# A change to a kernel

A Trainium2 kernel in raw Bass. Each change is traced through the code before it is run; then its result is given, and at the end why.

## The inputs

From the reference program:

~~~python
D_MODEL = 1024
BATCH = 1
SEQ = 512
DEPTH = 2
ATT_HEADS = 8
ATT_KV_GROUPS = 2
ATT_HPG = ATT_HEADS // ATT_KV_GROUPS
HEAD_DIM = 64
D_ATT = ATT_HEADS * HEAD_DIM
D_KV = ATT_KV_GROUPS * HEAD_DIM
N_BRANCH = 3
CMP_LEN = 32
CMP_STRIDE = 16
CMP_HIDDEN = 256
SLC_BLOCK = 64
SLC_TOPN = 16
WINDOW = 512
Q_BLOCK = 128
SEL_FORCE = 1.0e4
REL_BUCKETS = 32
REL_MAX_DIST = 128
GMLP_GROUPS = 4
GMLP_GROUP_DIM = 64
D_GMLP = GMLP_GROUPS * GMLP_GROUP_DIM
GMLP_CHUNK = 128
SSM_HEADS = 4
SSM_HEAD_DIM = 64
D_SSM = SSM_HEADS * SSM_HEAD_DIM
SSM_GROUPS = 2
SSM_STATE = 128
SSM_CONV = 4
SSM_CHUNK = 256
D_XBC = D_SSM + 2 * SSM_GROUPS * SSM_STATE
D_MIX = D_ATT + D_GMLP + D_SSM
D_ATT_IN = D_ATT + 6 * D_KV + ATT_HEADS * N_BRANCH
D_GMLP_IN = 2 * D_GMLP
D_SSM_IN = D_SSM + D_XBC + SSM_HEADS
D_IN = D_ATT_IN + D_GMLP_IN + D_SSM_IN
D_FF = 2816
N_SUB = 3
ALPHA = (2 * DEPTH) ** 0.25
BETA = (8 * DEPTH) ** -0.25
LN_EPS = 1e-5
_first_inputs = first_inputs
D_MIX_2 = D_MODEL
def setup_inputs(seed=0):
    out = dict(first_inputs(seed))
    for name, value in second_inputs(seed + 1).items():
        if name != "x":
            out[name + "_2"] = value
    return out
def setup_inputs(seed=0):
    import zlib
    import numpy as np
    out = dict(_drawn_inputs(seed))
    spreads = {}
    factors = {'dn_norm_g_2': 5.558, 'sc_norm_g_2': 3.063, 'norm2_g_2': 2.956, 'final_norm_g_2': 2.863}
    for name, (base, spread) in spreads.items():
        noise = np.random.default_rng([zlib.crc32(name.encode()), seed]).standard_normal(out[name].shape)
        drawn = base * np.exp(spread * noise) if base else spread * noise
        out[name] = __import__('jax').numpy.asarray(drawn.astype(out[name].dtype))
    for name, factor in factors.items():
        out[name] = (out[name] * factor).astype(out[name].dtype)
    return out
~~~

## The kernel

This version passes the check below. Parts that the changes do not touch are left out, as marked.

~~~python
import math
from collections import namedtuple
from contextlib import ExitStack, contextmanager
import numpy as np
import concourse.bass as bass
from concourse import mybir
F32 = mybir.dt.float32
F32R = mybir.dt.float32r
ALU = mybir.AluOpType
ACT = mybir.ActivationFunctionType
AX = mybir.AxisListType
P = 128
T = 512
TT = T // P
D = 1024
DT = D // P
F = 2816
FT = F // P
# ... lines 19 to 22 left out
HEADS, GROUPS, HD = 8, 2, 64
HPG = HEADS // GROUPS
# ... lines 25 to 28 left out
BUCKETS, MAX_DIST = 32, 128
Q_OFF = 0
KC_OFF = HEADS * HD
VW_OFF = KC_OFF + 5 * KV
GATE_OFF = KC_OFF + 6 * KV
GMLP_OFF = GATE_OFF + HEADS * N_BRANCH
# ... lines 35 to 44 left out
DH, DHD, DCONV = 4, 128, 4
# ... lines 46 to 50 left out
def rel_bucket_onehot():
    dist = T - 1 - np.arange(T + P)
    n = np.maximum(dist, 0)
    exact = BUCKETS // 2
    nf = np.maximum(n, 1).astype(np.float32)
    large = exact + (np.log(nf / exact) / math.log(MAX_DIST / exact) * (BUCKETS - exact)).astype(np.int32)
    bucket = np.where(n < exact, n, np.minimum(large, BUCKETS - 1))
    out = np.zeros((BUCKETS + 1, T + P), np.float32)
    seen = dist >= 0
    out[bucket[seen], np.nonzero(seen)[0]] = 1
    out[BUCKETS, ~seen] = 1
    return np.roll(out, 1 - P, axis=1)
# ... lines 63 to 69 left out
        out[:, n, :] = ((i[:, None] // (2 * m) == i[None, :] // (2 * m))
                        & ((i // m) % 2 == 0)[:, None] & ((i // m) % 2 == 1)[None, :])
    return out
class Memory:
    pass
class Ahead:
    def __init__(self, nc, tag, load, slots=2, first=None, count=0):
        self.landed = [nc.alloc_semaphore(f"{tag}_ahead{s}") for s in range(slots)]
        self.load = lambda sp: load(sp, self.landed)
        self.first, self.count = first, count
    def first_high_act(self, act, M):
        act.wait_ge(self.landed[0], self.count)
        high, _, raw = self.first(M)
        return act.copy(high, raw)
    def first_low_dve(self, dve, M):
        high, low, raw = self.first(M)
        return low_part(dve, low, raw, high)
HELD = []
@contextmanager
def stage(nc, name, signals, ahead=None):
    names = signals.split()
    sems = [nc.alloc_semaphore(f"{name}_{s}") for s in names]
    with nc.Block(name) as block:
        yield block, namedtuple("Signals", names)(*sems)
    cleared = sems + (ahead.landed if ahead else [])
    nc.clear_and_free_semaphores(cleared)
    held = [nc.alloc_semaphore(f"{name}_held{sem.num}", num=sem.num) for sem in cleared]
    for sem in HELD:
        nc.release_semaphore(sem)
    HELD[:] = held
def const(nc, value, name):
    return nc.inline_tensor(np.ascontiguousarray(value, np.float32), name=name).ap()
def tensors(nc, memory, prefix):
    return lambda name, *shape: memory.enter_context(nc.sbuf_tensor(prefix + name, [P, *shape], F32))
PITCH = 256
def rounded(nc, memory, prefix):
    return lambda name, *shape: memory.enter_context(nc.sbuf_tensor(prefix + name, [P, *shape], F32R, align_bytes=PITCH))
def product(pe, out, stationary, moving, first, last):
    (sh, sl), (mh, ml) = stationary, moving
    pe.matmul(out, sh, mh, start=first, stop=False, skip_group_check=True)
    pe.matmul(out, sh, ml, start=False, stop=False, skip_group_check=True)
    return pe.matmul(out, sl, mh, start=False, stop=last, skip_group_check=True)
def low_part(dve, low, value, high):
    return dve.tensor_tensor(low, value, high.bitcast(F32), ALU.subtract)
def chain(engine, sem):
    done = [0]
    def link(instruction):
        done[0] += 1
        instruction.then_inc(sem, 1)
        engine.wait_ge(sem, done[0])
# ... lines 120 to 140 stand in the diff
                sp.dma_start(M.xr[:, i, :], I.x[0, i * P:(i + 1) * P, :]).then_inc(S.x_landed, 16)
            for l in range(DEPTH):
# ... lines 143 to 153 stand in the diff
        @block.gpsimd
        def _(pool):
            for n, c in enumerate(order):
                for k in (0, 4):
                    pool.dma_start(ada[:, n, k:k + 4], I.ada_w[0].rearrange("(k p) n -> p k n", p=P)[:, k:k + 4, T * c:T * (c + 1)]
# ... lines 159 to 166 stand in the diff
                for i in range(TT):
                    mm = pe.transpose(M.ps[:, d % 4, i * P:(i + 1) * P], M.xr[:, i, d * P:(d + 1) * P], M.ident[:])
                mm.then_inc(S.turned, 1)
            pe.wait_ge(S.vectors_landed, 16 * 3 * DEPTH)
            for l in range(DEPTH):
                mm = pe.transpose(M.ps[:, 6, P * l:P * l + 120], vectors[0:120, l, :], M.ident[0:120, 0:120])
# ... lines 173 to 266 stand in the diff
                if d > 4:
                    low(d - 1)
            low(DT - 1)
ADA_SIGNALS = " ada0_landed ada1_landed ada_mac ada_partial ada_column mod_chain mod_ready mod_turned mod_copied mod_stored"
ADA_K, ADA_PARTS = 2, 3
class Ada:
    def __init__(self, M, I, columns, finished):
        self.columns, self.finished = columns, finished
        self.M, self.I, self.pieces = M, I, len(columns) * (DT // ADA_K)
    def load(self, queue, S, n):
        l, c = self.columns[n // (DT // ADA_K)]
        k = ADA_K * (n % (DT // ADA_K))
        src = self.I.ada_w[l].rearrange("(k p) n -> p k n", p=P)[:, k:k + ADA_K, T * c:T * (c + 1)]
        queue.dma_start(self.slots[:, n % 2], src).then_inc([S.ada0_landed, S.ada1_landed][n % 2], 16)
    def sum(self, dve, S, n):
        chunk, k = n // (DT // ADA_K), ADA_K * (n % (DT // ADA_K))
        part = self.part[:, chunk % ADA_PARTS, :]
        dve.wait_ge([S.ada0_landed, S.ada1_landed][n % 2], 16 * (n // 2 + 1))
        if k == 0 and chunk >= ADA_PARTS:
            dve.wait_ge(S.ada_column, chunk - ADA_PARTS + 1)
        for j in range(ADA_K):
            if k + j == 0:
                dve.tensor_scalar(part, self.slots[:, n % 2, j, :], self.M.ccol[:, 0:1], None, ALU.mult).then_inc(S.ada_mac, 1)
            else:
                dve.wait_ge(S.ada_mac, ADA_K * n + j)
                dve.scalar_tensor_tensor(out=part, in0=self.slots[:, n % 2, j, :], scalar=self.M.ccol[:, k + j:k + j + 1],
                                         in1=part, op0=ALU.mult, op1=ALU.add).then_inc(S.ada_mac, 1)
    def columns_pe(self, pe, S, chunk):
        l, c = self.columns[chunk]
        pe.wait_ge(S.ada_mac, DT * (chunk + 1))
        for q in range(T // P):
            mm = pe.matmul(self.M.ps[:, 7, 4 * c + q:4 * c + q + 1], self.part[:, chunk % ADA_PARTS, q * P:(q + 1) * P],
                           self.M.ones[:, 0:1], start=True, stop=True)
        mm.then_inc(S.ada_column, 1)
    def places(self):
        at, out = 0, []
        for part, l, s in self.finished:
            out.append((part, l, s, at))
            at += 16 if part == "shift" else 8
        return out, at
    def finish_dve(self, dve, S):
        M = self.M
        link = chain(dve, S.mod_chain)
        dve.wait_ge(S.ada_column, len(self.columns))
        for part, l, s, at in self.places()[0]:
            shift, scale, gate = (M.ps[:, 7, 24 * s + 8 * w:24 * s + 8 * (w + 1)] for w in range(3))
            bias = [M.columns[:, l, 24 * s + 8 * w:24 * s + 8 * (w + 1)] for w in range(3)]
            first, second = M.mod[:, at:at + 8], M.mod[:, at + 8:at + 16]
            if part == "shift":
                pl, psub = (l, s - 1) if s else (l - 1, 2)
                g = M.columns[:, pl, 72 + 8 * psub:80 + 8 * psub]
                b = M.columns[:, pl, 96 + 8 * psub:104 + 8 * psub]
# ... lines 319 to 327 left out
        dve.sem_inc(S.mod_ready, 1)
    def turn_pe(self, pe, S):
        n = self.places()[1]
        pe.wait_ge(S.mod_ready, 1)
        pe.transpose(self.M.ps[0:n, 6, 0:P], self.M.mod[:, 0:n], self.M.ident[:]).then_inc(S.mod_turned, 1)
# ... lines 333 to 336 left out
    def store(self, sp, S):
        sp.wait_ge(S.mod_copied, 1)
        for part, l, s, at in self.places()[0]:
            w, n = (slice(0, 2), 16) if part == "shift" else (slice(2, 3), 8)
# ... lines 341 to 344 left out
DOWN_SIGNALS = (" gate_landed vec_landed rows_scaled rows_high rows_split down_done "
                "y_ready z_ready mean_ready square_ready shifted var_ready root_ready rstd_ready value_ready h_ready turned h_high "
                "h_low x_chain out_landed next_high next_low")
CARRY_SIGNALS = " carry_high carry_low"
HALF = DT // 2
def half_tile(M, part, i, h):
    return part[:, HALF * h:HALF * (h + 1), i * P:(i + 1) * P]
def half_bank(M, i, h):
    return M.ps[:, 2 * i + h, :].rearrange("p (d n) -> p d n", n=P)
def carry_high(act, S, M):
    act.copy(half_tile(M, M.h_high, TT - 1, 1), half_bank(M, TT - 1, 1)).then_inc(S.carry_high, 1)
def carry_low(dve, S, M):
    i = TT - 2
    low_part(dve, half_tile(M, M.h_low, i, 1), half_bank(M, i, 1), half_tile(M, M.h_high, i, 1)).then_inc(S.carry_low, 1)
    dve.wait_ge(S.carry_high, 1)
    i = TT - 1
    low_part(dve, half_tile(M, M.h_low, i, 1), half_bank(M, i, 1), half_tile(M, M.h_high, i, 1)).then_inc(S.carry_low, 1)
class Down:
    SLOTS = 4
    def __init__(self, nc, memory, tag, M, I, boundary, w_down, raw, rows_high, rows_low, following, gate=None, gate_there=False, extra=0):
        sb = tensors(nc, memory, tag + "_")
        self.following, self.gate_there, self.extra = following, gate_there, extra
        self.nc, self.M, self.I, self.boundary = nc, M, I, boundary
# ... lines 368 to 376 left out
    def load_vectors(self, sp, S, gate_free=False):
        M, I, b = self.M, self.I, self.boundary
        if gate_free:
            sp.wait_ge(S.residual, 3 * TT)
        row = lambda ap: ap.partition_broadcast(P)
        if b.kind in ("ln", "ln_rms") and not self.gate_there:
            sp.dma_start(self.gate[:], row(M.mod_dram[b.layer, b.sub, 2])).then_inc(S.gate_landed, 16)
# ... lines 384 to 390 left out
        for vec, src in zip(self.vec, sources):
            sp.dma_start(vec[:], row(src)).then_inc(S.vec_landed, 16)
# ... lines 393 to 411 left out
    def low_dve(self, dve, S, f):
        return low_part(dve, self.low[f % self.SLOTS], self.raw[f % self.raws], self.high[f % self.SLOTS])
    def products(self, pe, i, f, act_parts, columns=range(2)):
# ... lines 415 to 417 left out
        for c in columns:
# ... lines 419 to 441 left out
    def turn_pe(self, pe, S, i):
        if self.boundary.kind == "final":
            return
        pe.wait_ge(S.h_ready, i + 1)
        for d in range(DT):
            if i == TT - 1 and d == HALF:
                mm.then_inc(S.turned, 1)
                pe.wait_ge(S.h_ready, i + 2)
# ... lines 450 to 452 left out
    def square_act(self, act, S, i, column, bias=None):
        M = self.M
# ... lines 455 to 460 left out
        M = self.M
# ... lines 462 to 468 left out
        M, kind = self.M, self.boundary.kind
# ... lines 470 to 490 left out
        M = self.M
# ... lines 492 to 503 left out
    def high_norm(self, act, S, i):
        M = self.M
        act.wait_ge(S.turned, i + 1)
        if i == TT - 1:
            act.copy(half_tile(M, M.h_high, i, 0), half_bank(M, i, 0)).then_inc(S.h_high, 1)
        else:
            act.copy(M.h_high[:, :, i * P:(i + 1) * P], M.ps[:, 2 * i:2 * i + 2, :].rearrange("p c (d n) -> p (c d) n", n=P)
                     ).then_inc(S.h_high, 1)
    def low_norm(self, dve, S, i):
        M = self.M
        tokens = slice(i * P, (i + 1) * P)
        dve.wait_ge(S.h_high, i + 1)
        if i >= TT - 2:
            return low_part(dve, half_tile(M, M.h_low, i, 0), half_bank(M, i, 0), half_tile(M, M.h_high, i, 0)).then_inc(S.h_low, 1)
        low_part(dve, M.h_low[:, :, tokens], M.ps[:, 2 * i:2 * i + 2, :].rearrange("p c (d n) -> p (c d) n", n=P),
                 M.h_high[:, :, tokens]).then_inc(S.h_low, 1)
# ... lines 520 to 535 left out
        M = self.M
# ... lines 537 to 551 left out
    def norm_dve(self, dve, S):
        M, kind = self.M, self.boundary.kind
# ... lines 554 to 559 left out
        for i in range(TT):
# ... lines 561 to 584 left out
            for cols in [slice(0, D)] if i < TT - 1 else [slice(c * T, (c + 1) * T) for c in range(2)]:
                if kind == "ln":
                    dve.scalar_tensor_tensor(out=ht[:, cols], in0=ht[:, cols], scalar=rstd, in1=self.vec[1][:, cols], op0=ALU.mult,
                                             op1=ALU.add).then_inc(S.h_ready, 1)
                else:
                    dve.scalar_tensor_tensor(out=ht[:, cols], in0=x[:, cols], scalar=rstd, in1=self.vec[0][:, cols], op0=ALU.mult,
                                             op1=ALU.mult).then_inc(S.h_ready, 1)
# ... lines 592 to 595 left out
    def twice_dve(self, dve, S):
        M = self.M
        def value(i):
            self.rstd_dve(dve, S, 8 + i, M.rstd[:, TT + i:TT + i + 1], 2 * i + 1)
            for cols in [slice(0, D)] if i < TT - 1 else [slice(c * T, (c + 1) * T) for c in range(2)]:
                dve.scalar_tensor_tensor(out=self.ht[:, i, cols], in0=M.xr[:, i, cols], scalar=M.rstd[:, TT + i:TT + i + 1],
                                         in1=self.vec[2][:, cols], op0=ALU.mult, op1=ALU.mult).then_inc(S.h_ready, 1)
# ... lines 603 to 622 left out
    def store_sp(self, sp, S):
        for i in range(TT - 1):
            sp.wait_ge(S.h_ready, i + 1)
            sp.dma_start(self.boundary.out[0, i * P:(i + 1) * P, :], self.ht[:, i, :]).then_inc(S.out_landed, 16)
        for c in range(2):
            cols = slice(c * T, (c + 1) * T)
            sp.wait_ge(S.h_ready, TT + c)
# ... lines 630 to 632 left out
class Residual:
    def __init__(self, nc, memory, tag, M, I, layer, sub):
        sb = tensors(nc, memory, tag + "_")
        self.M, self.I, self.layer, self.sub = M, I, layer, sub
# ... lines 637 to 641 left out
        x, M = self.M.xr[:, i, :], self.M
# ... lines 643 to 658 left out
def ffn(nc, M, I, tag, w_gate, w_up, w_down, boundary, mine, ahead=None, ada=None, residual=None, hid=None, carried=True):
    signals = ("wide_high wide_split projected silu_done hidden_done "
               "first_high first_split rows0_landed rows1_landed rows2_landed")
    signals += DOWN_SIGNALS + CARRY_SIGNALS + (ADA_SIGNALS if ada else "") + (RESIDUAL_SIGNALS if residual else "")
    with ExitStack() as memory, stage(nc, tag, signals, mine) as (block, S):
        sb, sr = tensors(nc, memory, tag + "_"), rounded(nc, memory, tag + "_")
        kept = hid is not None
        hid = hid if kept else sb("hid", FT, T)
# ... lines 667 to 670 left out
        res = Residual(nc, memory, tag, M, I, *residual) if residual else None
        down = Down(nc, memory, tag, M, I, boundary, w_down, [rows[:, s, :] for s in range(3)], row_slots(w_high), row_slots(w_low),
                    ahead, res.g if res else None)
        down.rows_landed = [S.rows0_landed, S.rows1_landed, S.rows2_landed]
        down.ht = hid[:, 0:2 * TT, :].rearrange("p (i c) n -> p i (c n)", i=TT)
        done_first = 1 if carried else 0
        if ada:
            ada.slots = rows[:, 0:2].rearrange("p s (k n) -> p s k n", k=ADA_K)
            ada.part = sb("ada_part", ADA_PARTS, T)
        landed = mine.landed
        view = lambda w, s: w[:, s].rearrange("p (w k n) -> p w k n", w=2, k=DT)
        @block.sync
        def _(sp):
# ... lines 684 to 691 left out
            if ada:
                ada.store(sp, S)
# ... lines 694 to 703 left out
        if ada:
            @block.gpsimd
            def _(pool):
                for n in range(ada.pieces):
                    if n >= 2:
                        pool.wait_ge(S.ada_mac, ADA_K * (n - 1))
                    ada.load(pool, S, n)
        ada_last = FT - 7
        ada_at = [f * ada.pieces // ada_last for f in range(ada_last + 1)] if ada else None
        ada_chunks = lambda f: [c for c in range(len(ada.columns)) if ada_at[f - 1] < 4 * (c + 1) <= ada_at[f]]
        @block.tensor
        def _(pe):
            for f in range(FT):
# ... lines 717 to 719 left out
                if ada and 1 <= f - 2 <= ada_last:
                    for c in ada_chunks(f - 2):
                        ada.columns_pe(pe, S, c)
                if f >= 2:
                    pe.wait_ge(S.hidden_done, f - 1)
                if f == 0:
                    for k in range(DT):
# ... lines 727 to 730 left out
                        for which in range(2):
                            w = (ffn_first(M)[0][:, which], ffn_first(M)[1][:, which]) if k == 0 else (high[:, which, k], low[:, which, k])
                            mm = product(pe, bank(which), w, (M.h_high[:, k, :], M.h_low[:, k, :]), k == 0, k == DT - 1)
                else:
                    pe.wait_ge(S.wide_split, f)
                    for which in range(2):
                        for k in range(DT):
                            mm = product(pe, bank(which), (high[:, which, k], low[:, which, k]),
                                         (M.h_high[:, k, :], M.h_low[:, k, :]), k == 0, k == DT - 1)
                mm.then_inc(S.projected, 1)
                if ada and f == ada_last + 3:
                    ada.turn_pe(pe, S)
# ... lines 743 to 754 left out
        @block.scalar
        def _(act):
# ... lines 757 to 766 left out
            def split_rows(f):
# ... lines 768 to 772 left out
                act.copy(hid_high[:, f % 4], hid[:, f, :]).then_inc(S.rows_high, 1)
# ... lines 774 to 792 left out
        @block.vector
        def _(dve):
            def split(f):
                dve.wait_ge(S.wide_high, f)
                low_part(dve, w_low[:, f % 2], M.raw[:, f % 2], w_high[:, f % 2]).then_inc(S.wide_split, 1)
            def hidden(f):
# ... lines 799 to 801 left out
                dve.tensor_tensor(hid[:, f, :], sil[:, f % 2, :], M.ps[:, 2 * (f % 2) + 1, :], ALU.mult).then_inc(S.hidden_done, 1)
            def low_rows(f):
# ... lines 804 to 807 left out
                low_part(dve, hid_low[:, f % 4], hid[:, f, :], hid_high[:, f % 4]).then_inc(S.rows_split, 1)
            def ada_pieces(f):
                if ada and 1 <= f <= ada_last:
                    for n in range(ada_at[f - 1], ada_at[f]):
                        ada.sum(dve, S, n)
# ... lines 813 to 815 left out
            for k in range(1, DT):
# ... lines 817 to 819 left out
                low_part(dve, view(w_low, 0)[:, :, k], M.raw[:, 0].rearrange("p (w k n) -> p w k n", w=2, k=DT)[:, :, k],
                         view(w_high, 0)[:, :, k]).then_inc(S.first_split, 1)
            split(1)
            for f in range(2, FT):
# ... lines 824 to 828 left out
                if ada and f == ada_last + 3:
                    ada.finish_dve(dve, S)
                if ada and f == ada_last + 5:
                    ada.copy_dve(dve, S)
# ... lines 833 to 848 left out
    for cols, src in pieces[c]:
# ... lines 850 to 854 left out
class Chunks:
    WIDTH = 256
    def __init__(self, nc, memory, tag, M, pieces, landed):
        self.M, self.pieces, self.landed = M, pieces, landed
        self.raw = M.raw[:].rearrange("p s (k n) -> p s k n", k=DT)
        self.high, self.low = (rounded(nc, memory, tag + "_")(name, 2, DT, self.WIDTH) for name in ("w_high", "w_low"))
# ... lines 861 to 874 left out
        cols = slice(0, self.width[0])
# ... lines 876 to 879 left out
    def first_low(self, dve, S):
        cols = slice(0, self.width[0])
        for k in range(1, DT):
# ... lines 883 to 885 left out
            low_part(dve, self.low[:, 0, k, cols], self.raw[:, 0, k, cols], self.high[:, 0, k, cols]).then_inc(S.first_split, 1)
    def round_high(self, act, S, c):
        act.wait_ge(self.landed[c % 2], self.landings[c])
        cols = slice(0, self.width[c])
        act.copy(self.high[:, c % 2, :, cols], self.raw[:, c % 2, :, cols]).then_inc(S.w_high, 1)
    def round_low(self, dve, S, c):
        dve.wait_ge(S.w_high, c)
        cols = slice(0, self.width[c])
        low_part(dve, self.low[:, c % 2, :, cols], self.raw[:, c % 2, :, cols], self.high[:, c % 2, :, cols]).then_inc(S.w_split, 1)
    def parts(self, c, k, cols):
        return self.high[:, c % 2, k, cols], self.low[:, c % 2, k, cols]
def project(nc, M, I, tag, chunks, tiles, others=(), mine=None, ahead=None, dve_steps=None, act_steps=None, residual=None, pe_steps=None,
# ... lines 898 to 904 left out
    with ExitStack() as memory, stage(nc, tag, signals, mine) as (block, S):
        W = Chunks(nc, memory, tag, M, chunks, mine.landed)
        done = {"act": S.act_evacuated, "dve": S.dve_evacuated}
        res = Residual(nc, memory, tag, M, I, *residual) if residual else None
        @block.sync
        def _(sp):
            W.load_all(sp, S, 2, ahead)
        @block.gpsimd
        def _(pool):
            with nc.allow_non_contiguous_dma(reason="small vectors as columns"):
# ... lines 915 to 925 left out
        @block.tensor
        def _(pe):
            for n, (c, cols, i, _, _) in enumerate(tiles):
# ... lines 929 to 934 left out
                for k in range(DT):
# ... lines 936 to 940 left out
                    if i is None:
                        mm = product(pe, M.ps[0:cols.stop - cols.start, n % banks, :], w, (M.h_high[:, k, :], M.h_low[:, k, :]), k == 0, k == DT - 1)
# ... lines 943 to 993 left out
    cols = lambda a, n: slice(a, a + n)
# ... lines 995 to 1075 left out
def mixer1_attend(nc, M, A, I, l, mine, ahead):
# ... lines 1077 to 1089 left out
    with ExitStack() as memory, stage(nc, f"attn_{l}", signals, mine) as (block, S):
        sb = tensors(nc, memory, f"attn_{l}_")
# ... lines 1092 to 1095 left out
        sums, denom = sb("sums", 4, GROUPS, 2), sb("denom", 4, GROUPS, 2)
# ... lines 1097 to 1206 left out
            def copy(m):
                act.wait_ge(S.turned, 2 * m + 1)
                if m >= 2:
                    act.wait_ge(S.pv, m - 1)
                act.copy(turned[:, m % 2, 0, 0:keys(m)], M.ps[:, 2, 0:keys(m)]).then_inc(S.first_copied, 1)
# ... lines 1212 to 1240 left out
        def _(dve):
# ... lines 1242 to 1255 left out
            def copy(m):
                dve.wait_ge(S.turned, 2 * m + 2)
                if m >= 2:
                    dve.wait_ge(S.pv, m - 1)
                dve.tensor_copy(turned[:, m % 2, 1, 0:keys(m)], M.ps[:, 3, 0:keys(m)]).then_inc(S.second_copied, 1)
            def combine(p):
# ... lines 1262 to 1264 left out
                dve.tensor_scalar(d, sums[:, p % 4], 1e-30, None, ALU.max).then_inc(S.norm_chain, 1)
# ... lines 1266 to 1280 left out
            def dense(half):
                evacuate("dve", dve, half)
                for c, q in next_pieces(half):
                    high, low, raw = piece(c, q)
                    dve.wait_ge(S.w_high, split_count(c) - PIECES + q + 1)
                    low_part(dve, low, raw, high).then_inc(S.w_split, 1)
# ... lines 1287 to 1314 left out
            for k in range(DT):
                dve.wait_ge(S.first_high, k + 1)
                low_part(dve, W.low[:, 0, k], W.raw[:, 0, k], W.high[:, 0, k]).then_inc(S.first_split, 1)
# ... lines 1318 to 1346 left out
def mixer1_rest(nc, M, A, I, l, mine, ahead):
# ... lines 1348 to 1350 left out
    both = GROUPS * pitch
    half = PAIRS // 2
    with ExitStack() as memory, stage(
# ... lines 1354 to 1357 left out
        sb = tensors(nc, memory, f"rest_{l}_")
# ... lines 1359 to 1374 left out
        row = out_slot(M, 0)[:, 0:T // 2]
# ... lines 1376 to 1385 left out
        def _(pe):
# ... lines 1387 to 1410 left out
            def outputs(g):
# ... lines 1412 to 1416 left out
                for k in range(TT):
                    for h in range(hpg * g, hpg * (g + 1)):
                        mm = pe.matmul(M.ps[HD * (h % hpg):HD * (h % hpg + 1), 2, k * P:T], xdt[:, k, h * HD:(h + 1) * HD],
                                       decay[:, h, starts[k]:starts[k] + T - k * P], start=(k == 0), stop=(k == TT - 1),
                                       skip_group_check=True)
# ... lines 1422 to 1469 left out
            def sums_col():
                pe.matmul(M.ps[:, 2, 0:TT * SH], tri[:, 0:P], A.a[:].rearrange("p i h -> p (i h)"), start=True, stop=False,
                          skip_group_check=True)
# ... lines 1473 to 1556 left out
        def _(act):
# ... lines 1558 to 1572 left out
            def copy(i):
                act.wait_ge(S.turned, i + 1)
                if i:
                    act.wait_ge(S.values, i)
                act.copy(turned_c[0:N_CMP, 0:HPG * P], M.ps[0:N_CMP, 6, :]).then_inc(S.first_copied, 1)
            def high_local(pair):
                act.wait_ge(S.local_turned, pair + 1)
                act.copy(M.h_high[:, n_local + pair, :], M.ps[:, 1, :]).then_inc(S.local_high, 1)
            def high_mix(i):
                act.wait_ge(S.values, i + 1)
                act.copy(M.h_high[:, 0:n_local, tokens(i)], mixed).then_inc(S.mix_high, 1)
# ... lines 1584 to 1616 left out
            act.copy(M.first_high[:], row).then_inc(S.row_high, 1)
# ... lines 1618 to 1623 left out
            for g in range(SG):
                act.wait_ge(S.ssd_ready, g + 1)
                act.copy(M.h_high[:, n_ssd + g, :], xbc[:, g, :]).then_inc(S.ssd_high, 1)
            high_mix(3)
        @block.vector
        def _(dve):
            link = chain(dve, S.chain)
            spread = lambda ap: ap.unsqueeze(2).to_broadcast([P, HEADS, N_CMP])
            def weigh(g, k):
                n, w, at = TT * g + k, T - k * P, starts[k]
                heads = decay[:, hpg * g:hpg * (g + 1), at:at + w]
# ... lines 1635 to 1637 left out
                dve.tensor_tensor(heads, heads, M.ps[:, 0, 0:w].unsqueeze(1).to_broadcast([P, hpg, w]), ALU.mult).then_inc(S.weighted, 1)
            def probabilities(i):
                s, d = score_c[:, i], denom_c[:, i, :]
                dve.wait_ge(S.scores, i + 1)
                for g in range(GROUPS):
                    heads = slice(HPG * g, HPG * (g + 1))
# ... lines 1644 to 1659 left out
            def copy(i):
                dve.wait_ge(S.turned, i + 1)
                if i:
                    dve.wait_ge(S.values, i)
                dve.tensor_copy(turned_c[0:N_CMP, HPG * P:], M.ps[0:N_CMP, 7, :]).then_inc(S.second_copied, 1)
            def low_mix(i):
                dve.wait_ge(S.mix_high, i + 1)
                low_part(dve, M.h_low[:, 0:n_local, tokens(i)], mixed, M.h_high[:, 0:n_local, tokens(i)]).then_inc(S.mix_low, 1)
# ... lines 1668 to 1682 left out
            def low_local(pair):
                dve.wait_ge(S.local_high, pair + 1)
                low_part(dve, M.h_low[:, n_local + pair, :], M.ps[:, 1, :], M.h_high[:, n_local + pair, :]).then_inc(S.local_low, 1)
# ... lines 1686 to 1705 left out
            def ws_mask():
                dve.wait_ge(S.ws_turned, 1)
                dve.tensor_tensor(wsT[:], M.ps[:, 3, :].rearrange("p (g t) -> p g t", g=GG),
                                  tri[:, 0:P].unsqueeze(1).to_broadcast([P, GG, P]), ALU.mult).then_inc(S.ws_copied, 1)
# ... lines 1710 to 1782 left out
            dve.tensor_tensor(row, row, A.gate[:, 0:T // 2], ALU.mult).then_inc(S.row_scaled, 1)
# ... lines 1784 to 1807 left out
def mix_out(nc, M, I, tag, w_out, boundary, mine, ahead, gate=None, first=False):
    with ExitStack() as memory, stage(nc, tag, "first_scaled first_high first_split" + DOWN_SIGNALS, mine) as (block, S):
        sb, sr = tensors(nc, memory, tag + "_"), rounded(nc, memory, tag + "_")
# ... lines 1811 to 1859 left out
        def _(dve):
# ... lines 1861 to 1868 left out
            for c in range(2):
                dve.wait_ge((S.first_high, S.rows_high)[c], 1)
                low_part(dve, half(down.low[0], c), half(down.raw[0], c), half(down.high[0], c)).then_inc((S.first_split, S.rows_split)[c], 1)
# ... lines 1872 to 1884 left out
        sb = tensors(nc, outer, f"a{l}_")
# ... lines 1886 to 1922 left out
def mixer2_project(nc, M, A, I, l, mine, ahead):
    cols = lambda a, n: slice(a, a + n)
    def copy(engine, dst):
        return lambda e, ps, i: (e.copy if engine == "act" else e.tensor_copy)(dst, ps)
# ... lines 1927 to 1962 left out
    def conv_silu(u):
        def step(act, S):
            act.wait_ge(S.conv_done, u + 1)
            act.activation(A.qkv[:, u, :], A.qkv[:, u, :], ACT.Silu).then_inc(S.silu_done, 1)
            if u < 2 * DH:
                act.wait_ge(S.silu_done, u + 1)
                if u >= 4:
                    act.wait_ge(S.summed, u - 3)
                act.activation(A.sq[:, u % 4, :], A.qkv[:, u, :], ACT.Square).then_inc(S.square_ready, 1)
            if u >= 3 and u % 2 and u < 2 * DH + 2:
                for v in (u - 3, u - 2):
                    which = v // DH
                    act.wait_ge(S.summed, v + 1)
# ... lines 1976 to 1983 left out
    def sums(u):
        def step(pe, S):
# ... lines 1986 to 1988 left out
            pe.matmul(M.ps[:, 4 + u % 4, :], M.ones[:], A.sq[:, u % 4, :], start=True, stop=True).then_inc(S.summed, 1)
# ... lines 1990 to 2012 left out
        link(dve.scalar_tensor_tensor(out=A.dt_r[:], in0=A.dt_u[:], scalar=-1.0, in1=A.dt_e[:], op0=ALU.add, op1=ALU.subtract))
# ... lines 2014 to 2058 left out
def mixer2_delta(nc, M, A, I, l, mine, ahead):
# ... lines 2060 to 2062 left out
    with ExitStack() as memory, stage(nc, f"delta_{l}", "sums chain gains gain_exp g_rows diff decay rows_exp q_scaled kk qk "
# ... lines 2064 to 2071 left out
        heads = lambda ap: ap.rearrange("p (h c) -> p h c", h=DH)
        cols = lambda ap, i: ap[:, DH * i:DH * (i + 1)].unsqueeze(2).to_broadcast([P, DH, P])
# ... lines 2074 to 2077 left out
        row = out_slot(M, 0)[:, 0:T // 2]
# ... lines 2079 to 2096 left out
        def _(pe):
# ... lines 2098 to 2114 left out
            pe.matmul(M.ps[:, 7, 16:32], M.ones[:], g_all, start=True, stop=True).then_inc(S.sums, 1)
# ... lines 2116 to 2236 left out
        def _(act):
# ... lines 2238 to 2267 left out
            def high_gated(c):
# ... lines 2269 to 2271 left out
                act.copy(M.h_high[:, DH + c, :], A.scT[:, c, :]).then_inc(S.sc_high, 1)
            def copy(u):
                n, i = u // TT, u % TT
                act.wait_ge(S.t1, u + 1)
                if n > 1:
                    act.wait_ge(S.x_up, u - 2 * TT + 1)
                act.copy(T1[:, i], M.ps[:, first_bank(u)]).then_inc(S.t1_copied, 1)
# ... lines 2279 to 2307 left out
            act.copy(M.first_high[:], row).then_inc(S.row_high, 1)
            def high_output(i):
                act.wait_ge(S.mix_turned, i + 1)
                act.copy(M.h_high[:, 0:DH, i * P:(i + 1) * P], heads(M.ps[:, 4 + i % 2])).then_inc(S.mix_high, 1)
# ... lines 2312 to 2324 left out
        def _(dve):
            link, gate_link = chain(dve, S.chain), chain(dve, S.gate_chain)
            def low(e):
                dve.wait_ge(S.w_high, e + 1)
                low_part(dve, w_low[:, e % 2], raw(e), w_high[:, e % 2]).then_inc(S.w_split, 1)
# ... lines 2330 to 2377 left out
            dve.wait_ge(S.sums, 1)
# ... lines 2379 to 2384 left out
            for i in range(TT):
# ... lines 2386 to 2409 left out
                dve.tensor_tensor(heads(A.vb[:, i]), heads(M.ps[:, 5]), cols(beta_all, i), ALU.mult).then_inc(S.prep_free, 1)
            def update(u):
                n, i = u // TT, u % TT
                b = first_bank(u)
                if n == 0:
                    dve.wait_ge(S.t1, u + 1)
                    dve.tensor_tensor(heads(X[:, i]), eye, heads(M.ps[:, b]), ALU.subtract).then_inc(S.xy_ready, 1)
# ... lines 2417 to 2443 left out
            def gate_output(i):
# ... lines 2445 to 2449 left out
                dve.tensor_tensor(heads(A.mix[:, i, :]), heads(A.mix[:, i, :]), cols(A.root, i), ALU.mult).then_inc(S.o_normed, 1)
            def low_output(i):
                dve.wait_ge(S.mix_high, i + 1)
                tokens = slice(i * P, (i + 1) * P)
                low_part(dve, M.h_low[:, 0:DH, tokens], heads(M.ps[:, 4 + i % 2]), M.h_high[:, 0:DH, tokens]).then_inc(S.mix_ready, 1)
# ... lines 2455 to 2484 left out
        sb = tensors(nc, outer, f"b{l}_")
# ... lines 2486 to 2510 left out
def program(nc, I, out):
    HELD.clear()
    with ExitStack() as memory:
        sb, sr = tensors(nc, memory, "m_"), rounded(nc, memory, "m_")
        M = Memory()
        M.xr = sb("xr", TT, D)
        M.h_high, M.h_low = sr("h_high", DT, T), sr("h_low", DT, T)
        M.ident, M.tri, M.ones = sb("ident", P), sb("tri", T + 3 * P), sb("ones", P)
        M.raw = sb("raw", 2, 2 * D)
        M.first_high, M.first_low = sr("first_high", 2 * P), sr("first_low", 2 * P)
        M.stat, M.nmean, M.rstd = sb("stat", 16), sb("nmean", TT), sb("rstd", 2 * TT)
        M.ps = memory.enter_context(nc.psum_tensor("m_ps", [P, 8, T], F32))
        wide = lambda tag, l, n: ffn_ahead(nc, M, f"{tag}_{l}", I.ffn_w1[l, n], I.ffn_w3[l, n])
        wide2 = lambda l: ffn_ahead(nc, M, f"ffn3_{l}", I.ffn_w_gate_2[l], I.ffn_w_up_2[l])
        with ExitStack() as inner:
            sb = tensors(nc, inner, "m_")
            M.ccol, M.columns, M.mod, M.mod_rows = sb("ccol", DT), sb("columns", DEPTH, 120), sb("mod", 72), sb("mod_rows", P)
# ... lines 2528 to 2534 left out
            hid = tensors(nc, first_memory, "m_")("hid", FT, T)
            setup(nc, M, I, first_ahead, hid)
            for l in range(DEPTH):
                first = l == 0
                columns = [(l, c) for c in range(4 if first else 6, 16)]
                finished = ([("gate", 0, 0)] if first else []) + [("shift", l, 1), ("gate", l, 1), ("shift", l, 2)]
                project_ahead = chunks_ahead(nc, M, f"proj1_{l}", mixer1_part(I.w_in[l], EARLY))
                ffn(nc, M, I, f"ffn0_{l}", I.ffn_w1[l, 0], I.ffn_w3[l, 0], I.ffn_w2[l, 0], Boundary("ln", l, 0),
                    first_ahead, project_ahead, ada=Ada(M, I, columns, finished), residual=None if first else (l - 1, 2),
                    hid=hid if first else None, carried=not first)
# ... lines 2545 to 2548 left out
                if first:
                    after = first_ahead = wide("ffn0", 1, 0)
                    boundary = Boundary("ln", l, 2)
                    ada = Ada(M, I, [(0, 16), (0, 17)] + [(1, c) for c in range(6)],
                              [("gate", 0, 2), ("shift", 1, 0), ("gate", 1, 0)])
                else:
                    after = chunks_ahead(nc, M, "proj2_0", mixer2_chunks(I.w_in_2[0]))
                    boundary = Boundary("ln_rms", l, 2, I.norm1_g_2[0])
                    ada = Ada(M, I, [(1, 16), (1, 17)], [("gate", 1, 2)])
                ffn(nc, M, I, f"ffn2_{l}", I.ffn_w1[l, 1], I.ffn_w3[l, 1], I.ffn_w2[l, 1], boundary, ffn_second, after,
                    ada=ada, residual=(l, 1))
        sb = tensors(nc, memory, "m_")
        M.levels, M.mask_neg = sb("levels", LEVELS, P), sb("mask_neg", P)
# ... lines 2562 to 2588 left out
~~~

## The check

Each version is built for the chip and then run in the instruction-level simulator with its race detector on. The run must end, and the outputs must be finite and agree with the reference within bounds. A version can fail by a data race, a semaphore race, a deadlock, NaN or inf, wrong values, a read of memory that it has not written, or a refusal by the build. The simulator fills memory that was never written with NaN and refuses most reads of bytes that still belong to an earlier tile.

## Change 1, to the kernel above

~~~diff
--- before.py
+++ after.py
@@ -120,21 +120,23 @@
         return instruction
     return link
 def setup(nc, M, I, ahead, hid):
-    order = [2, 0, 3, 1]
+    order, summed = [2, 0, 3, 1], [0, 1, 3]
     with stage(nc, "setup", "consts tri_landed onehot x_landed rel_landed mask_row turned copied tape_ready tape_copied "
                "c_landed c_ready vectors_landed vectors_turned vectors_copied "
-               "ada0 ada1 ada2 ada3 ada4 ada5 ada6 ada7 ada_mac ada_partial ada_column mod_chain mod_ready h_value h_high h_ready") as (block, S), ExitStack() as memory:
+               "ada0 ada1 ada2 ada3 ada4 ada5 ada6 ada7 ada_mac ada_partial ada_column ada_direct mod_chain h_value h_high h_ready") as (block, S), ExitStack() as memory:
         sb = tensors(nc, memory, "s_")
         onehot, relx, vectors = sb("onehot", T + P), sb("relx", HEADS), sb("vectors", DEPTH, P)
         flat = hid[:].rearrange("p f n -> p (f n)")
         tape = flat[:, KEPT * T:KEPT * T + HEADS * (T + P)].rearrange("p (h n) -> p h n", h=HEADS)
         ada, part = sb("ada_chunks", 4, DT, T), sb("ada_part", 2, T)
-        xT, h, mod = hid[:, 0:DT, :], sb("h", 4, T), sb("mod", 2 * DT)
+        xT, value_at, mod = hid[:, 0:DT, :], sb("h", 4, T), sb("mod", 2 * DT)
         ada_landed = [S.ada0, S.ada1, S.ada2, S.ada3, S.ada4, S.ada5, S.ada6, S.ada7]
         @block.sync
         def _(sp):
             with nc.allow_non_contiguous_dma(reason="one vector as columns"):
                 sp.dma_start(M.ccol[:], I.c[0].rearrange("(k p) -> p k", p=P)).then_inc(S.c_landed, 16)
+            sp.dma_start(relx[0:BUCKETS, :], I.rel_bias).then_inc(S.rel_landed, 16)
+            sp.dma_start(onehot[0:BUCKETS + 1, :], const(nc, rel_bucket_onehot(), "c_bucket")).then_inc(S.onehot, 16)
             sp.dma_start(M.ident[:], const(nc, np.eye(P), "c_ident")).then_inc(S.consts, 16)
             sp.dma_start(M.ones[:], const(nc, np.ones((P, P)), "c_ones")).then_inc(S.consts, 16)
             for i in range(TT):
@@ -143,11 +145,10 @@
                 sp.dma_start(vectors[0:72, l, :], I.ada_b[l].rearrange("(r n) -> r n", n=P)).then_inc(S.vectors_landed, 16)
                 sp.dma_start(vectors[72:96, l, :], I.ln_g[l].rearrange("s (d n) -> (s d) n", n=P)).then_inc(S.vectors_landed, 16)
                 sp.dma_start(vectors[96:120, l, :], I.ln_b[l].rearrange("s (d n) -> (s d) n", n=P)).then_inc(S.vectors_landed, 16)
-            sp.dma_start(onehot[0:BUCKETS + 1, :], const(nc, rel_bucket_onehot(), "c_bucket")).then_inc(S.onehot, 16)
-            sp.dma_start(relx[0:BUCKETS, :], I.rel_bias).then_inc(S.rel_landed, 16)
             sp.dma_start(M.tri[:], const(nc, triangle(), "c_tri")).then_inc(S.tri_landed, 16)
             sp.wait_ge(S.ada_partial, 2)
             ahead.load(sp)
+            sp.wait_ge(S.ada_partial, 3)
             sp.wait_ge(S.tape_copied, 2 * HEADS)
             sp.dma_start(M.tape_dram.rearrange("h p n -> p h n"), tape).then_inc(M.tape_stored, 16)
             sp.wait_ge(S.tri_landed, 16)
@@ -159,8 +160,21 @@
                                    ).then_inc(ada_landed[2 * n + k // 4], 16)
         @block.tensor
         def _(pe):
+            def tape_rows(h):
+                row = relx[0:BUCKETS + 1, h:h + 1].to_broadcast([BUCKETS + 1, P])
+                if h >= 2:
+                    pe.wait_ge(S.tape_copied, 2 * (h - 1))
+                pe.matmul(M.ps[:, 4 + h % 2, :], row, onehot[0:BUCKETS + 1, 0:T], start=True, stop=True).then_inc(S.tape_ready, 1)
+                pe.matmul(M.ps[:, h % 2, 0:P], row, onehot[0:BUCKETS + 1, T:T + P],
+                          start=True, stop=True).then_inc(S.tape_ready, 1)
+            pe.wait_ge(S.onehot, 16)
+            pe.wait_ge(S.rel_landed, 16)
+            pe.wait_ge(S.mask_row, 1)
+            for h in range(HEADS):
+                tape_rows(h)
             pe.wait_ge(S.consts, 32)
             pe.wait_ge(S.x_landed, 16 * TT)
+            pe.wait_ge(S.tape_copied, 2 * HEADS)
             for d in range(DT):
                 if d >= 4:
                     pe.wait_ge(S.copied, d - 3)
@@ -173,94 +187,92 @@
             mm.then_inc(S.vectors_turned, 1)
             def ada_column(n):
                 c = order[n]
-                pe.wait_ge(S.ada_partial, n + 1)
+                pe.wait_ge(S.ada_partial, summed.index(n) + 1)
                 for q in range(T // P):
-                    mm = pe.matmul(M.ps[:, 7, 4 * c + q:4 * c + q + 1], part[:, n % 2, q * P:(q + 1) * P], M.ones[:, 0:1], start=True, stop=True)
+                    mm = pe.matmul(M.ps[:, 7, 4 * c + q:4 * c + q + 1], part[:, summed.index(n) % 2, q * P:(q + 1) * P], M.ones[:, 0:1],
+                                   start=True, stop=True)
                 mm.then_inc(S.ada_column, 1)
-            def tape_rows(h):
-                row = relx[0:BUCKETS + 1, h:h + 1].to_broadcast([BUCKETS + 1, P])
-                if h >= 2:
-                    pe.wait_ge(S.tape_copied, 2 * (h - 1))
-                pe.matmul(M.ps[:, 4 + h % 2, :], row, onehot[0:BUCKETS + 1, 0:T], start=True, stop=True).then_inc(S.tape_ready, 1)
-                pe.matmul(M.ps[:, h % 2, 0:P], row, onehot[0:BUCKETS + 1, T:T + P],
-                          start=True, stop=True).then_inc(S.tape_ready, 1)
+            def ada_direct(n):
+                pe.wait_ge(S.c_ready, 1)
+                pe.wait_ge(S.copied, DT)
+                for k in range(DT):
+                    if k % 4 == 0:
+                        pe.wait_ge(ada_landed[2 * n + k // 4], 16)
+                    for q in range(T // P):
+                        mm = pe.matmul(M.ps[:, 2, q:q + 1], ada[:, n, k, q * P:(q + 1) * P], M.ccol[:, k:k + 1], start=(k == 0 and q == 0),
+                                       stop=(k == DT - 1), skip_group_check=True)
+                mm.then_inc(S.ada_direct, 1)
             ada_column(0)
-            pe.wait_ge(S.onehot, 16)
-            pe.wait_ge(S.rel_landed, 16)
-            pe.wait_ge(S.mask_row, 1)
-            pe.wait_ge(S.copied, DT)
-            for n in range(1, 4):
-                for h in range(3 * n - 3, min(3 * n, HEADS)):
-                    tape_rows(h)
-                ada_column(n)
+            ada_column(1)
+            ada_direct(2)
+            ada_column(3)
         @block.scalar
         def _(act):
             act.wait_ge(S.c_landed, 16)
             act.activation(M.ccol[:], M.ccol[:], ACT.Silu).then_inc(S.c_ready, 1)
+            for h in range(HEADS):
+                act.wait_ge(S.tape_ready, 2 * h + 2)
+                act.copy(tape[:, h, 0:T], M.ps[:, 4 + h % 2, :]).then_inc(S.tape_copied, 1)
+                act.copy(tape[:, h, T:], M.ps[:, h % 2, 0:P]).then_inc(S.tape_copied, 1)
             for d in range(DT):
                 act.wait_ge(S.turned, d + 1)
                 act.copy(xT[:, d, :], M.ps[:, d % 4, :]).then_inc(S.copied, 1)
-            def tape_copies(heads):
-                for h in heads:
-                    act.wait_ge(S.tape_ready, 2 * h + 2)
-                    act.copy(tape[:, h, 0:T], M.ps[:, 4 + h % 2, :]).then_inc(S.tape_copied, 1)
-                    act.copy(tape[:, h, T:], M.ps[:, h % 2, 0:P]).then_inc(S.tape_copied, 1)
-            def high_values(features):
-                for d in features:
-                    act.wait_ge(S.h_value, d + 1)
-                    act.copy(M.h_high[:, d, :], h[:, d % 4, :]).then_inc(S.h_high, 1)
-            tape_copies(range(3))
-            high_values(range(4))
-            tape_copies(range(3, HEADS))
-            high_values(range(4, DT))
+            for d in range(DT):
+                act.wait_ge(S.h_value, d + 1)
+                act.copy(M.h_high[:, d, :], value_at[:, d % 4, :]).then_inc(S.h_high, 1)
         @block.vector
         def _(dve):
             dve.memset(relx[BUCKETS:BUCKETS + 1, :], MASKED).then_inc(S.mask_row, 1)
             dve.wait_ge(S.c_ready, 1)
             link = chain(dve, S.mod_chain)
             def ada_chunk(n):
+                m = summed.index(n)
                 dve.wait_ge(ada_landed[2 * n], 16)
-                if n >= 2:
-                    dve.wait_ge(S.ada_column, n - 1)
-                dve.tensor_scalar(part[:, n % 2, :], ada[:, n, 0, :], M.ccol[:, 0:1], None, ALU.mult).then_inc(S.ada_mac, 1)
+                if m >= 2:
+                    dve.wait_ge(S.ada_column, m - 1)
+                dve.tensor_scalar(part[:, m % 2, :], ada[:, n, 0, :], M.ccol[:, 0:1], None, ALU.mult).then_inc(S.ada_mac, 1)
                 for k in range(1, DT):
                     if k == 4:
                         dve.wait_ge(ada_landed[2 * n + 1], 16)
-                    dve.wait_ge(S.ada_mac, n * (DT - 1) + k)
-                    dve.scalar_tensor_tensor(out=part[:, n % 2, :], in0=ada[:, n, k, :], scalar=M.ccol[:, k:k + 1],
-                                             in1=part[:, n % 2, :], op0=ALU.mult, op1=ALU.add
+                    dve.wait_ge(S.ada_mac, m * (DT - 1) + k)
+                    dve.scalar_tensor_tensor(out=part[:, m % 2, :], in0=ada[:, n, k, :], scalar=M.ccol[:, k:k + 1],
+                                             in1=part[:, m % 2, :], op0=ALU.mult, op1=ALU.add
                                              ).then_inc(S.ada_mac if k < DT - 1 else S.ada_partial, 1)
             def columns(n):
                 c = order[n]
-                dve.wait_ge(S.ada_column, n + 1)
+                if n in summed:
+                    dve.wait_ge(S.ada_column, summed.index(n) + 1)
+                else:
+                    dve.wait_ge(S.ada_direct, 1)
                 cols = mod[:, 4 * c:4 * c + 4]
-                link(dve.tensor_tensor(cols, M.ps[:, 7, 4 * c:4 * c + 4], M.columns[:, 0, 4 * c:4 * c + 4], ALU.add))
+                sums = M.ps[:, 7, 4 * c:4 * c + 4] if n in summed else M.ps[:, 2, 0:4]
+                link(dve.tensor_tensor(cols, sums, M.columns[:, 0, 4 * c:4 * c + 4], ALU.add))
                 if c >= 2:
                     link(dve.tensor_scalar(cols, cols, 1.0, None, ALU.add))
             def value(d):
                 if d >= 4:
                     dve.wait_ge(S.h_ready, d - 3)
                 dve.wait_ge(S.copied, d + 1)
-                dve.tensor_scalar(h[:, d % 4, :], xT[:, d, :], mod[:, DT + d:DT + d + 1], mod[:, d:d + 1],
+                dve.tensor_scalar(value_at[:, d % 4, :], xT[:, d, :], mod[:, DT + d:DT + d + 1], mod[:, d:d + 1],
                                   ALU.mult, ALU.add).then_inc(S.h_value, 1)
             def low(d):
                 dve.wait_ge(S.h_high, d + 1)
-                low_part(dve, M.h_low[:, d, :], h[:, d % 4, :], M.h_high[:, d, :]).then_inc(S.h_ready, 1)
+                low_part(dve, M.h_low[:, d, :], value_at[:, d % 4, :], M.h_high[:, d, :]).then_inc(S.h_ready, 1)
             ada_chunk(0)
+            ada_chunk(1)
             dve.wait_ge(S.vectors_turned, 1)
             dve.tensor_copy(M.columns[:], M.ps[:, 6, 0:DEPTH * P].rearrange("p (l n) -> p l n", l=DEPTH)[:, :, 0:120]
                             ).then_inc(S.vectors_copied, 1)
             dve.wait_ge(S.vectors_copied, 1)
+            dve.wait_ge(S.ada_column, 2)
             columns(0)
-            ada_chunk(1)
             columns(1)
             for d in range(4):
                 value(d)
-            ada_chunk(2)
-            columns(2)
+            ada_chunk(3)
             for d in range(4):
                 low(d)
-            ada_chunk(3)
+            columns(2)
             columns(3)
             for d in range(4, DT):
                 value(d)
~~~

### Trace

1. The diff, hunk by hunk.
 - Header: adds `summed = [0, 1, 3]`, drops signal `mod_ready`, adds `ada_direct`, renames `h` to `value_at`.
 - Sync: the `relx` and `onehot` loads move to the front, and a wait `ada_partial >= 3` is added before the tape store.
 - Tensor: `tape_rows` for all heads comes first (banks 4, 5, 0, 1), then `tape_copied >= 16`, then the transposes (banks 0 to 3). `ada_column` now indexes `ada_partial` and `part` by position in `summed`. New `ada_direct(2)` writes bank 2, columns 0 to 3.
 - Scalar: all tape copies, then all xT copies, then all high values.
 - Vector: `ada_chunk` counts by m, `columns` picks bank 7 or bank 2, and the order becomes chunks 0, 1; columns 0, 1; values 0 to 3; chunk 3; lows 0 to 3; columns 2, 3.

2. Names. `S.mod_ready` leaves the setup stage. The setup code stands whole between the diff and the listing, and none of its lines waits on or increments it; the `mod_ready` in `Ada` belongs to ffn stages. One signal leaves and one enters, so the semaphore count is unchanged. The old tensor `h` is used only by `value`, `low` and the high copy, all renamed.

3. Tape on the tensor queue. The operands are `relx[0:33, h]` and `onehot[0:33]`. Rows 0 to 31 come from the DMA on `rel_landed`, row 32 from `dve.memset` on `mask_row`, and onehot from its own DMA. All three waits precede the loop.
 Trips: h=0 writes banks 4 and 0, bringing `tape_ready` to 2; h=1 writes banks 5 and 1, 4. h=2 waits `tape_copied >= 2`, both copies of head 0. h=7 waits 12, heads 0 to 5. ACT waits `2*h+2`, so 2 up to 16, and increments twice per head, ending at 16. PE writes and ACT reads on one bank are always separated by these counts.

4. Could the transposes collide with the last tape reads in banks 0 and 1? `pe.wait_ge(S.tape_copied, 2 * HEADS)` asks for 16, the final value, before d=0. Then d=4 waits `copied >= 1` and d=7 waits 4, which frees bank d%4 each time. ACT meets its copies after the tape loop, in the order PE produces them. Banks are safe.

5. Deadlock at the start? DVE does the memset before waiting on `c_ready`. ACT waits `c_landed`, does Silu, then waits for the tape. PE needs two DMAs and the memset. No engine waits on a later step of another, so the chain runs.

6. Does the tape share bytes with xT? `xT = hid[:, 0:DT]` and the tape begins at `KEPT*T`; KEPT is in omitted lines. Its location is untouched. The tape is 8*640 = 5120 elements, ten of the 22 rows of hid, so disjoint placement is possible. If they overlapped, the old late tape copies would already have raced with `value(4..7)`, which only waited on `copied`, in a version stated to pass. The new order adds no overlap of bytes.

7. DVE chunk sums. Chunk n=0, m=0: `ada_mac` becomes 1, k=1 waits 1, k=6 raises it to 7, k=7 waits 7 and raises `ada_partial` to 1. Chunk n=1, m=1: the first op makes 8, k=1 waits 7+1=8, k=7 waits 14, partial 2. Chunk n=3, m=2: it waits `ada_column >= 1`, uses slot 0, k=1 waits 15, k=7 waits 21, partial 3. Each wait equals the count just reached. Its loads are `ada_landed[6]` and `[7]`, matching `2*n + k//4`.
 PE `ada_column(0)`, `(1)`, `(3)` wait partial 1, 2, 3 and read slots 0, 1, 0. These are the right slots, and slot 0 is rewritten only after `ada_column` reached 1.

8. Direct sum: are four interleaved groups in bank 2 sound? `start=(k == 0 and q == 0)` marks only the first matmul. By the Trainium skill's PSUM page, that start clears the written bits of the whole 2 KiB bank over the written quadrants, here all four since M=128. For q=1 to 3 at k=0 there is no start, the bits are clear, so each overwrites its column and sets its bit. At k=1 to 7 all four columns accumulate. The groups use disjoint columns, the first idiom on that page. With start at every q, earlier columns' bits would be lost; the code avoids that.
 Operands: the stationary is `ada[:, 2, k, 128q:128q+128]`, the moving is `M.ccol[:, k:k+1]`. The result at output partition m is the sum over p and k of weight times c, which is what the old `part` followed by ones gave. Both are fp32 in SBUF with 128 partitions, and N=1.

9. Order around bank 2 and the inputs. Transposes d=2 and d=6 wrote it, and `pe.wait_ge(S.copied, DT)` waits for all eight ACT copies. `c_ready` guards the in-place Silu of ccol. `ada_landed[4]` is waited at k=0 and `[5]` at k=4, both to 16, one DMA each. The increment sits on the last matmul; matmuls complete in program order, so `ada_direct = 1` covers all 32.

10. Bank 7, PE writes against DVE reads. `columns(0)` alone would need `ada_column >= 1`, while PE could be writing `ada_column(1)` into the same bank. Is this open? The added `dve.wait_ge(S.ada_column, 2)` comes before it, so both are complete. The next bank 7 write, `ada_column(3)`, needs partial 3, which DVE raises after `columns(0)` and `columns(1)` have been waited out by `link`. `columns(2)` reads bank 2 while PE may write bank 7: different banks. `columns(3)` waits 2+1=3, the last write. DVE reading bank 6 may coincide with PE in bank 7, also different banks, and `vectors_turned` guards bank 6.

11. Values. `order` gives c = 2, 0, 3, 1. `value(0..3)` reads `mod[8..11]` (c=2) and `mod[0..3]` (c=0), both linked. `value(4..7)` reads 12 to 15 (c=3, from bank 2, with 1.0 added since c>=2) and 4 to 7 (c=1). `columns(2)` and `(3)` precede them. `value(4)` waits `h_ready >= 1`, and `low(0..3)` has been issued; `value(7)` waits 4. `low(d)` waits `h_high >= d+1`, raised by ACT after `h_value`. No cycle.

12. Sync queue. `ahead.load` still follows partial 2. The new wait for 3 needs DVE chunk 3, which depends on PE columns 0 and 1, ACT copies and pool loads, none of them on the tape store. The store still follows `tape_copied >= 16`. Bank 7 scale columns of layer 0, sub 0 are now missing for c=3; the first ffn's `finished` lists ("gate", 0, 0) and later parts, and lines 319 to 327 are omitted, but a gate takes its slice at 16 to 23, filled by chunks 4 and 5.

13. Weighing. No fault was met in counts, banks, slots or operands. The riskiest new access is the interleaved accumulation in bank 2, closed by `start=(k == 0 and q == 0)` together with `pe.wait_ge(S.copied, DT)`. Next is the bank 7 read, closed by `dve.wait_ge(S.ada_column, 2)`. The forecast is a pass, with residual doubt for omitted lines.

Verdict before the run: it passes the check (chance of passing: 90 in 100).

### Result

The version passed the check. It also gave the right result on a Trainium2 chip.

## Why change 1 passed

A near version failed with a data race:

~~~text
PsumBankConflict: PSUM bank conflict (core 0): DVE READ(m_ps) and the earlier PE WRITE(m_ps) both use PSUM bank 7, partitions 0-31, and nothing orders them: the earlier instruction is PE instruction #58 and engine DVE is only synchronized with PE instructions through #54.
Prior Instruction I-164 :  PE Matmult out=[dt.float32@m_ps_set+3587:[[4096, 128], [1, 1]]] in=[dt.float32@m_ones_set:[[128, 128], [1, 1]], dt.float32@s_ada_part_set+896:[[1024, 128], [1, 128]]] start_tensor_calc=True stop_tensor_calc=True tile_size=(128, 128) tile_position=(0, 0)  update:S[setup_ada_column]++1
[cut]
~~~

From that version to this one:

~~~diff
--- before.py
+++ after.py
@@ -265,4 +265,5 @@
                             ).then_inc(S.vectors_copied, 1)
             dve.wait_ge(S.vectors_copied, 1)
+            dve.wait_ge(S.ada_column, 2)
             columns(0)
             columns(1)
~~~

The weakest place is the DVE read in `columns(0)` of PSUM bank 7. Its own wait asks only for `ada_column >= 1`. Now `ada_chunk(1)` runs before it, so `ada_partial` is already 2 and PE may be writing `ada_column(1)` into that bank.

The near version lacks `dve.wait_ge(S.ada_column, 2)`, and its message fits. PE #58 writes offset 3587 = 7*512 + 3, bank 7, column 3. It reads `part` at 896 = 512 + 384, slot 1, q=3: the last matmul of `ada_column(1)`. DVE was ordered only through #54, the last of `ada_column(0)`. The reader is likely `columns(0)`; the message is cut before naming it. Columns 8 to 11 against column 3 do not overlap, but the message's rule, and the Trainium skill's PSUM page, go by bank and quadrant.

Before the change, `ada_chunk(1)` stood after `columns(0)`, so that program order on DVE kept the second write back. In this version the write may go first, and the added wait holds the DVE read in `columns(0)` until it is complete. `ada_column(3)` needs `ada_partial` 3, raised by the chunk that follows both linked reads.

The direct sum holds as well: only its first matmul starts, so bank 2's bits are cleared once, and `pe.wait_ge(S.copied, DT)` frees the bank.

The trace in hindsight. Step 10 decided it: it asked whether `columns(0)` could meet PE in bank 7 and closed this with the added wait, which the near run confirms. Step 8 correctly closes the interleaved sums.

Step 6 is false in saying that `value(4..7)` "only waited on `copied`". It also waited on `h_ready >= d - 3`, and followed `columns(3)`, which waited for `ada_column >= 4`. Its disjointness of tape and xT rests on the left-out KEPT; the pass makes an overlap unlikely to exist, since xT copies would then meet the tape store. Step 12 leans in part on left-out lines of `finish_dve`; the pass shows no harm there.

To carry over. When sums are moved ahead of a PSUM read, recheck which matmuls they now release into the same bank and quadrant, even at other columns, and make the reader wait for those as well.
